# A change to a kernel

A Trainium2 kernel in Tile. Each change is traced through the code before it is run; then its result is given, and at the end why.

## The inputs

From the reference program:

~~~python
D_MODEL = 1024
BATCH = 1
SEQ = 1024
DEPTH = 1
CHUNK = 64
Q_BLOCK = 128
MLA_WIDTH = D_MODEL // 2
MLA_V_DIM = 64
MLA_HEADS = MLA_WIDTH // MLA_V_DIM
MLA_QK_NOPE = 64
MLA_QK_ROPE = 32
MLA_Q_RANK = D_MODEL // 4
MLA_KV_RANK = D_MODEL // 8
ROPE_THETA = 10000.0
GDN_WIDTH = D_MODEL // 4
GDN_HEAD_DIM = 64
GDN_HEADS = GDN_WIDTH // GDN_HEAD_DIM
GDN_CONV = 4
POOL_WIDTH = D_MODEL - MLA_WIDTH - GDN_WIDTH
POOL_WINDOWS = (2, 4, 8, 16)
POOL_GROUPS = 4
POOL_GROUP_DIM = POOL_WIDTH // POOL_GROUPS
MIX_WIDTH = MLA_WIDTH + GDN_WIDTH + POOL_WIDTH
IN_SIZES = (MLA_Q_RANK, MLA_KV_RANK, MLA_QK_ROPE, GDN_WIDTH, GDN_WIDTH, GDN_WIDTH, GDN_WIDTH, GDN_HEADS, GDN_HEADS, POOL_WIDTH)
IN_PROJ_DIM = sum(IN_SIZES)
N_GROUPS = 4
EXPERTS_PER_GROUP = 8
N_EXPERTS = N_GROUPS * EXPERTS_PER_GROUP
TOP_K = 2
EXPERT_FF = D_MODEL // 4
MOE_BLOCK = 128
DEEPNORM_ALPHA = (2 * DEPTH) ** 0.25
DEEPNORM_BETA = (8 * DEPTH) ** -0.25
LN_EPS = 1e-5
RMS_EPS = 1e-6
F32 = jnp.float32
def setup_inputs(seed=0):
    out = dict(first_inputs(seed))
    for name, value in second_inputs(seed + 1).items():
        if name != "x":
            out[name + "_2"] = value
    return out
def setup_inputs(seed=0):
    import zlib
    import numpy as np
    out = dict(_drawn_inputs(seed))
    spreads = {}
    factors = {'mla_q_norm': 8.0,
     'mla_kv_norm': 6.065,
     'gdn_out_norm': 3.46,
     'pool_scale': 3.654,
     'router_b_group': 8.0,
     'router_b_expert': 8.0,
     'ffn1_norm_2': 2.93,
     'mix_norm_2': 4.642,
     'na_rpb_2': 8.0,
     'ssm_lam_re_2': 64.0,
     'ssm_lam_im_2': 18.203,
     'ssm_log_dt_2': 18.929,
     'ssm_b_re_2': 35.968,
     'ssm_b_im_2': 37.375,
     'ssm_c_re_2': 35.597,
     'ssm_c_im_2': 35.936,
     'ssm_glu_b_2': 64.0,
     'ffn2_norm_2': 3.345,
     'ple_norm_2': 51.744}
    for name, (base, spread) in spreads.items():
        noise = np.random.default_rng([zlib.crc32(name.encode()), seed]).standard_normal(out[name].shape)
        drawn = base * np.exp(spread * noise) if base else spread * noise
        out[name] = __import__('jax').numpy.asarray(drawn.astype(out[name].dtype))
    for name, factor in factors.items():
        out[name] = (out[name] * factor).astype(out[name].dtype)
    return out
~~~

## The kernel

This version passes the check below. Parts that the changes do not touch are left out, as marked.

~~~python
import itertools
import math
from contextlib import ExitStack
import numpy as np
import concourse.bass as bass
import concourse.tile as tile
from concourse import mybir
from concourse._compat import with_exitstack
import concourse._compat as _compat
def _quiet(msg, *args, **kwargs):
    pass
_compat.warn_once_per_call_stack = _quiet
_compat.log.warn_once_per_call_stack = _quiet
F32 = mybir.dt.float32
F32R = mybir.dt.float32r
BF16 = mybir.dt.bfloat16
I32 = mybir.dt.int32
AF = mybir.ActivationFunctionType
ALU = mybir.AluOpType
AX = mybir.AxisListType
PSUM = bass.MemoryType.PSUM
DRAM = bass.MemoryType.DRAM
D = 1024
T = 1024
NH = 512
HEADS = 8
NEG = -1.0e30
ALPHA = 2.0 ** 0.25
LN_EPS = 1e-5
RMS_EPS = 1e-6
# ... lines 31 to 33 left out
    same = (p[:, None] // 64) == (p[None, :] // 64)
# ... lines 35 to 85 left out
VEC = {}
def _vec(name, width):
    VEC[name] = (sum(w for _, w in VEC.values()), width)
# ... lines 89 to 92 left out
NVEC = sum(w for _, w in VEC.values())
# ... lines 94 to 98 left out
    def put(name, a):
        s, w = VEC[name]
        v[:, s:s + w] = a
# ... lines 102 to 181 left out
    o["w2_out"] = ctile(np.asarray(x["w_out_2"])[0])
# ... lines 183 to 190 left out
def kernel_body(ctx: ExitStack, tc: tile.TileContext, I, C, out, taps=None, stop=99):
    nc = tc.nc
    taps = taps or {}
    sb = ctx.enter_context(tc.tile_pool(name="sb", bufs=1))
    pp = ctx.enter_context(tc.tile_pool(name="pp", bufs=1, space=PSUM))
    dr = ctx.enter_context(tc.tile_pool(name="dr", bufs=1, space=DRAM))
    def unit(tag, bufs):
        return lambda name="u", dt=F32: sb.tile([128, NH], dt, name=name, tag=tag, bufs=bufs)
    tA, tB, tC, tD, tE, tW = (unit(n, k) for n, k in (("A", 26), ("B", 16), ("C", 8), ("D", 10), ("E", 8), ("W", 12)))
    def raw(name="raw", cols=1024):
        return sb.tile([128, cols], F32, name=name, tag="raw", bufs=3)
    def tmp(name="tmp"):
        return sb.tile([128, NH], F32, name=name, tag="tmp", bufs=4)
    def tmpG(name="tmpG"):
        return sb.tile([128, NH], F32, name=name, tag="tmpG", bufs=2)
    def sub(name):
        return sb.tile([128, 1024], F32, name=name, tag="sub", bufs=2)
    def bank(tag, bufs):
        return lambda name="b": pp.tile([128, NH], F32, name=name, tag=tag, bufs=bufs)
    bkA, bkP, bkB = bank("bA", 3), bank("bP", 3), bank("bB", 2)
    def small(cols, name, dt=F32, bufs=2):
        return sb.tile([128, cols], dt, name=name, tag=f"s_{name}", bufs=bufs)
    def const(cols, name, dt=F32):
        return sb.tile([128, cols], dt, name=name)
    def late(cols, name):
        return sb.tile([128, cols], F32, name=name, tag="late", bufs=1)
    def tap(name, dst, src):
        if name in taps:
            nc.sync.dma_start(dst(taps[name]), src)
# ... lines 220 to 224 left out
    ident, run64, tot0, tot1, strict, lowerT, ropesel, before = (sqm(i) for i in range(8))
    ones = const(128, "ones")
    nc.vector.memset(ones, 1.0)
    def vec(name, j, w=1):
        s = VEC[name][0]
        return vecs[:, s + j:s + j + w]
    half = lambda h: slice(h * NH, (h + 1) * NH)
    def hilo(hi, lo, src):
        nc.scalar.copy(hi, src)
        nc.vector.tensor_sub(lo, src, hi.bitcast(F32))
    def mm3(ps, wh, wl, xh, xl, s, e):
        nc.tensor.matmul(ps, wh, xh, start=s, stop=False)
        nc.tensor.matmul(ps, wh, xl, start=False, stop=False)
        nc.tensor.matmul(ps, wl, xh, start=False, stop=e)
    class W2:
        def __init__(self, src, cols, alloc=None, eng=None, stage=None):
            r = (stage or raw)("raw")
            (eng or nc.sync).dma_start(r[:, :cols], src)
            self.parts = []
            for s in range(0, cols, NH):
                n = min(NH, cols - s)
                hi, lo = (alloc or tW)("wh", F32R), (alloc or tW)("wl", F32R)
                hilo(hi[:, :n], lo[:, :n], r[:, s:s + n])
                self.parts.append((hi, lo))
        def __call__(self, a, n):
            hi, lo = self.parts[a // NH]
            a %= NH
            return hi[:, a:a + n], lo[:, a:a + n]
    def rstd_rows(ps_ms, n, dim, eps):
        x = small(n, f"rx{n}", bufs=2 if n < 8 else 1)
        nc.vector.tensor_scalar(x, ps_ms, 1.0 / dim, eps, op0=ALU.mult, op1=ALU.add)
        s = small(n, f"rs{n}", bufs=2 if n < 8 else 1)
        nc.scalar.activation(s, x, AF.Sqrt)
        r = small(n, f"rr{n}", bufs=2 if n < 8 else 1)
        nc.vector.reciprocal(r, s)
        nc.vector.tensor_mul(s, r, r)
        nc.vector.tensor_mul(s, s, x)
        nc.vector.tensor_scalar(s, s, -0.5, 1.5, op0=ALU.mult, op1=ALU.add)
        nc.vector.tensor_mul(r, r, s)
        return r
    def sum_squares(srcs, bank):
        acc = tmp("acc")
        for i, s in enumerate(srcs):
            if i == 0:
                nc.scalar.activation(acc, s, AF.Square)
            else:
                t = tmp("sqt")
                nc.scalar.activation(t, s, AF.Square)
                nc.vector.tensor_add(acc, acc, t)
        for j in range(4):
            nc.tensor.matmul(bank[:, j:j + 1], acc[:, j * 128:(j + 1) * 128], ones[:, 0:1], start=True, stop=True)
    def bcast_rows(cols, bank):
        for j in range(4):
            nc.tensor.matmul(bank[:, j * 128:(j + 1) * 128], cols[:, j:j + 1].to_broadcast([128, 128]), ident,
                             start=True, stop=True)
    def rms_bcast(srcs, dim, alloc=bkA):
        b = alloc("ssq")
        sum_squares(srcs, b)
        r = rstd_rows(b[:, 0:4], 4, dim, RMS_EPS)
        b2 = alloc("rst")
        bcast_rows(r, b2)
        return b2
    cact = const(8, "cact")
    nc.scalar.activation(cact, vec("c", 0, 8), AF.Silu)
    def mod_sums(c0, alloc):
        acc = [alloc("macc") for _ in range(2)]
        for k in range(8):
            r = raw()
            nc.sync.dma_start(r, I["w_mod"][k * 128:(k + 1) * 128, c0:c0 + 1024])
            for s in range(2):
                if k == 0:
                    nc.vector.tensor_scalar_mul(acc[s], r[:, half(s)], cact[:, k:k + 1])
                else:
                    nc.vector.scalar_tensor_tensor(acc[s], r[:, half(s)], cact[:, k:k + 1], acc[s],
                                                   op0=ALU.mult, op1=ALU.add)
        return acc
    xt = {}
    def load_x(t, alloc=tB):
        a, b = alloc("x0"), alloc("x1")
        nc.scalar.dma_start(a, I["x"][t * 128:(t + 1) * 128, 0:512])
        nc.scalar.dma_start(b, I["x"][t * 128:(t + 1) * 128, 512:1024])
        return a, b
# ... lines 307 to 334 left out
    def proj_fm(j, h, w):
        b = bkA()
        for k in range(8):
            mm3(b, *w(k * 128, 128), *hT[k, h], k == 0, k == 7)
        return b
    def w_in_tile(j):
        return W2(I["w_in_fm"][j].rearrange("p k f -> p (k f)"), 1024)
# ... lines 342 to 413 left out
    yT = dr.tile([D, T], F32, name="yT")
    def store_yT(row, h, ps, scale=None, alloc=tmp):
        y = alloc("yo")
        if scale is None:
            nc.scalar.copy(y, ps)
        else:
            nc.scalar.mul(y, ps, scale)
        nc.sync.dma_start(yT[row * 128:(row + 1) * 128, half(h)], y)
        tap("yT", lambda a: a[row * 128:(row + 1) * 128, half(h)], y)
# ... lines 423 to 527 left out
        hi, lo = ckn[t // 4]
# ... lines 529 to 535 left out
    d_blk = dr.tile([3, 128, 1024], F32, name="d_blk")
    d_qk = dr.tile([8, 128, NH], F32, name="d_qk")
    d_kq = dr.tile([8, 128, NH], F32, name="d_kq")
    Am, m1 = {}, {}
    for t in range(8):
# ... lines 541 to 564 left out
        X, E = tA("X"), tA("E")
# ... lines 566 to 568 left out
        nc.scalar.activation(E, E, AF.Exp, scale=-1.0)
# ... lines 570 to 640 left out
    S, S_ = {}, late(512, "S")
# ... lines 642 to 706 left out
    SPLIT = {1: [1], 2: [2], 3: [3], 4: [4], 5: [3, 2], 6: [3, 3], 7: [4, 3], 8: [4, 4]}
    ym, hq, P_, cur = {}, {}, {}, {}
    def head_in(hd):
        w = W2(I["w_qk"][hd], 320)
        qT, kT = {}, {}
        for h in range(2):
# ... lines 713 to 721 left out
            kT[h] = kr[hd % 2, h]
            hilo(kT[h][0][0:64, :], kT[h][1][0:64, :], b[0:64, :])
        hq[hd] = qT, kT, small(8, "rsum")
    def scores(hd, qb):
# ... lines 726 to 729 left out
        for n in SPLIT[qb + 1]:
            b = bkA("sc")
            c = 0
            while c < n:
                kk = k0 + c
                m = min(n - c, 4 - kk % 4)
                kh, kl = (a[:, (kk % 4) * 128:(kk % 4 + m) * 128] for a in kT[kk // 4])
                mm3(b[:, c * 128:(c + m) * 128], qh, ql, kh, kl, True, kk + m < qb + 1)
                c += m
            k0 += n
            banks.append((b, n))
        b, n = banks[-1]
        nc.tensor.matmul(b[:, n * 128 - 64:n * 128], mrow[0:1, 0:128], mrow[0:1, 128:192], start=False, stop=True)
        mx = small(2, "mx", bufs=4)
        for i, (b, n) in enumerate(banks):
            nc.vector.tensor_reduce(mx[:, i:i + 1], b[:, 0:n * 128], axis=AX.X, op=ALU.max)
        if len(banks) == 2:
            nc.vector.tensor_max(mx[:, 0:1], mx[:, 0:1], mx[:, 1:2])
        nb = small(1, "nb", bufs=4)
        nc.vector.tensor_scalar_mul(nb, mx[:, 0:1], -scale)
        sm = small(2, "sm", bufs=4)
        P = []
        for i, (b, n) in enumerate(banks):
            p_ = tE("P")
            nc.scalar.activation(p_[:, 0:n * 128], b[:, 0:n * 128], AF.Exp, bias=nb, scale=scale, accum_out=sm[:, i:i + 1])
            P.append((p_, n))
        if len(banks) == 2:
            nc.vector.tensor_add(sm[:, 0:1], sm[:, 0:1], sm[:, 1:2])
        nc.vector.reciprocal(rsum[:, qb:qb + 1], sm[:, 0:1])
        P_[hd, qb] = P
    def weigh(hd, qb):
        kk = 0
        bo = cur["bo"]
        for i, (p_, n) in enumerate(P_.pop((hd, qb))):
            b = bkP("pt")
            for c in range(n):
                nc.tensor.transpose(b[:, c * 128:(c + 1) * 128], p_[:, c * 128:(c + 1) * 128], ident)
            pt = tE("PT")
            if (qb + i) % 2:
                nc.scalar.copy(pt[:, 0:n * 128], b[:, 0:n * 128])
# ... lines 770 to 775 left out
    def head_out(hd):
        bo, rsum = cur["bo"], hq.pop(hd)[2]
        if hd % 2 == 0:
            cur["ym"] = [tE("ym") for h in range(2)]
        ym = cur["ym"]
        for h in range(2):
# ... lines 782 to 790 left out
    modrows = dr.tile([4, 1024], F32, name="modrows")
    def mod_row(i):
        acc = sub("macc")
        for k in range(8):
            r = raw()
            nc.sync.dma_start(r, I["w_mod"][k * 128:(k + 1) * 128, 2048 + i * 1024:3072 + i * 1024])
            if k == 0:
                nc.vector.tensor_scalar_mul(acc, r, cact[:, k:k + 1])
            else:
                nc.vector.scalar_tensor_tensor(acc, r, cact[:, k:k + 1], acc, op0=ALU.mult, op1=ALU.add)
        bm = sub("bm")
        nc.sync.dma_start(bm[0:1, :], I["rows"][i:i + 1, :])
        for h in range(2):
# ... lines 804 to 809 left out
    LEAD = 1
# ... lines 811 to 827 left out
    def brow(src, i, alloc):
        if alloc is sub:
            a = sub("row")
            nc.scalar.dma_start(a, src[i:i + 1, :].to_broadcast([128, 1024]))
            return [a[:, half(h)] for h in range(2)]
        a = [alloc("row") for _ in range(2)]
        for h in range(2):
            nc.scalar.dma_start(a[h], src[i:i + 1, half(h)].to_broadcast([128, NH]))
        return a
    wo = [W2(I["w_out"][k * 128:(k + 1) * 128, :], 1024, (tW, tW, tW, tC, tC, tD, tD, tE)[k]) for k in range(8)]
    gt1, lg = brow(modrows, 0, sub), brow(I["rows"], 4, sub)
    sc2, sh2, lb = brow(modrows, 2, tE), brow(modrows, 1, tE), brow(I["rows"], 5, tA)
    yt = {}
    wr = late(288, "wr")
# ... lines 842 to 847 left out
    def layer_norm(r, g, b, outs):
        st = small(12, "st")
        for h in range(2):
            nc.vector.bn_stats(st[:, h * 6:(h + 1) * 6], r[h])
        mv = small(2, "mv")
        nc.vector.bn_aggr(mv, st.rearrange("p (h c) -> p h c", h=2))
        rs = rstd_rows(mv[:, 1:2], 1, 1.0, LN_EPS)
        for h in range(2):
            nc.vector.tensor_scalar(outs[h], r[h], mv[:, 0:1], rs, op0=ALU.subtract, op1=ALU.mult)
            nc.vector.tensor_mul(outs[h], outs[h], g[h])
            nc.gpsimd.tensor_add(outs[h], outs[h], b[h])
    h2d = [dr.tile([T, NH], F32, name=f"h2d{n}") for n in range(2)]
    r1d = [dr.tile([T, NH], F32, name=f"r1d{n}") for n in range(2)]
    bl = bkB("bl")
    def load_yt(h, ks):
        for k in ks:
            yt[k, h] = W2(yT[k * 128:(k + 1) * 128, half(h)], NH, tA)
    def load_xr(t):
        xr = raw("xr")
        nc.scalar.dma_start(xr, I["x"][t * 128:(t + 1) * 128, :])
        return xr
# ... lines 869 to 871 left out
    for t in range(8):
        xr = xr_next
        x1 = [tB("x1") for _ in range(2)]
        for n in range(2):
            b = bkA()
            for k in range(8):
                yh, yl = yt[k, t // 4]((t % 4) * 128, 128)
                mm3(b, yh, yl, *wo[k](n * NH, NH), k == 0, k == 7)
            u = tmp("u")
            nc.vector.tensor_mul(u, b, gt1[n])
            nc.vector.scalar_tensor_tensor(xr[:, half(n)], xr[:, half(n)], ALPHA, u, op0=ALU.mult, op1=ALU.add)
# ... lines 883 to 886 left out
        layer_norm([xr[:, half(h)] for h in range(2)], lg, lb, x1)
        h2 = [tD("h2") for _ in range(2)]
        for h in range(2):
            tap("x1", lambda a: a[t * 128:(t + 1) * 128, half(h)], x1[h])
# ... lines 891 to 896 left out
        for h in range(2):
            b = bkP()
            for k in range(4):
                nc.tensor.transpose(b[:, k * 128:(k + 1) * 128], h2[h][:, k * 128:(k + 1) * 128], ident)
            hT_ = tmp("h2T")
            nc.scalar.copy(hT_, b)
            for k in range(4):
# ... lines 904 to 908 left out
    pages, room = [], [0]
    def ctile(name, cols, dt=F32):
        if dt != F32:
            return const(cols, name, dt)
        if room[0] < cols:
            pages.append(tE("page"))
            room[0] = NH
        room[0] -= cols
        return pages[-1][:, NH - room[0] - cols:NH - room[0]]
    v3 = lambda a, n: a.rearrange("p (t c) -> p t c", t=8)
    V = nc.vector
    L = ctile("L", 288)
    V.tensor_add(v3(L, 36), v3(bl[:, 0:288], 36), br[:, None, :].to_broadcast([128, 8, 36]))
    L3 = v3(L, 36)
    def first_max(z, n, name):
        m, d, o, q = ctile(name + "m", 8), ctile(name + "d", 8 * n), ctile(name + "o", 8 * n), ctile(name + "q", 8)
        V.tensor_reduce(m, z, axis=AX.X, op=ALU.max)
        V.tensor_sub(v3(d, n), z, m[:, :, None].to_broadcast([128, 8, n]))
        V.tensor_scalar(o, d, 0.0, None, op0=ALU.is_equal)
        V.tensor_mul(v3(o, n), v3(o, n), desc8[:, None, 8 - n:8].to_broadcast([128, 8, n]))
        V.tensor_reduce(q, v3(o, n), axis=AX.X, op=ALU.max)
        V.tensor_tensor(v3(o, n), v3(o, n), q[:, :, None].to_broadcast([128, 8, n]), op=ALU.is_equal)
        return m, d, o
    _, gd, og = first_max(L3[:, :, 0:4], 4, "g")
    gp = ctile("gp", 8)
    nc.scalar.activation(gd, gd, AF.Exp)
    V.tensor_reduce(gp, v3(gd, 4), axis=AX.X, op=ALU.add)
# ... lines 936 to 942 left out
    m1_, _, o1 = first_max(v3(sel, 8), 8, "e")
    V.scalar_tensor_tensor(sel, o1, NEG, sel, op0=ALU.mult, op1=ALU.add)
    m2_, _, o2 = first_max(v3(sel, 8), 8, "f")
# ... lines 946 to 953 left out
    O = [tE(f"O{a}") for a in range(2)]
    for a, o in enumerate((o1, o2)):
        for g in range(4):
            V.tensor_mul(v3(O[a][:, 0:256], 32)[:, :, g * 8:(g + 1) * 8], v3(o, 8),
                         v3(og, 4)[:, :, g:g + 1].to_broadcast([128, 8, 8]))
    A_, Sx = tE("A_"), tE("Sx")
    V.tensor_add(A_[:, 0:256], O[0][:, 0:256], O[1][:, 0:256])
    V.memset(Sx[:, 0:32], 0.0)
# ... lines 962 to 971 left out
    V.tensor_scalar(xb, cnt, 128.0, None, op0=ALU.is_gt)
    for j in range(2, 8):
        V.scalar_tensor_tensor(xb, cnt, 128.0 * j, xb, op0=ALU.is_gt, op1=ALU.add)
    V.tensor_tensor_scan(xend, zero, xb, 0.0, op0=ALU.mult, op1=ALU.add)
# ... lines 976 to 980 left out
    for a in range(2):
        pm, p_, e_ = tE("pm"), ctile(f"pos{a}", 8), ctile(f"ex{a}", 8)
        sf, ov, xo = const(8, f"slotf{a}"), ctile(f"ov{a}", 8), ctile(f"xo{a}", 8)
        V.tensor_mul(pm[:, 0:256], O[a][:, 0:256], bp[:, 0:256])
# ... lines 985 to 989 left out
        V.scalar_tensor_tensor(xo, xo, 31.0, e_, op0=ALU.add, op1=ALU.subtract)
        V.tensor_scalar(ov, p_, 128.0, None, op0=ALU.is_ge)
        V.tensor_mul(xo, xo, ov)
        V.tensor_add(e_, e_, xo)
        V.scalar_tensor_tensor(sf, e_, 128.0, p_, op0=ALU.mult, op1=ALU.add)
        pos.append(p_)
        slotf.append(sf)
    bt = bkB("bt")
    for t in range(8):
        for a in range(2):
            R = tmp("R")
# ... lines 1001 to 1004 left out
    def slot_rows(ps, n, src, dst):
        f = small(n, f"sr{n}")
        V.tensor_scalar(src, ps, -1.0, 0.0, op0=ALU.add, op1=ALU.max)
        V.tensor_scalar(f, ps, 0.5, beyond, op0=ALU.is_lt, op1=ALU.mult)
        V.scalar_tensor_tensor(dst, ps, -1.0, f, op0=ALU.add, op1=ALU.add)
# ... lines 1010 to 1012 left out
    XMAX = 15
    gt2 = brow(modrows, 3, tE)
    def expert_block(rows, weights, dst, ws):
        xg = [tE("xg") for _ in range(2)]
        for n in range(2):
            nc.gpsimd.indirect_dma_start(out=xg[n], out_offset=None, in_=h2d[n],
                                         in_offset=bass.IndirectOffsetOnAxis(ap=rows, axis=0))
        wg, wu = weights("moe_w_gate", tA), weights("moe_w_up", tB)
        xT = []
        for h in range(2):
            b = bkB()
            for k in range(4):
                nc.tensor.transpose(b[:, k * 128:(k + 1) * 128], xg[h][:, k * 128:(k + 1) * 128], ident)
            hi, lo = tC("xTh", F32R), tC("xTl", F32R)
            hilo(hi, lo, b)
            xT.append((hi, lo))
        b = bkA()
        for i, w in enumerate((wg, wu)):
            for k in range(8):
                c = slice((k % 4) * 128, (k % 4 + 1) * 128)
                mm3(b[:, i * 256:(i + 1) * 256], xT[k // 4][0][:, c], xT[k // 4][1][:, c], *w[k // 4]((k % 4) * 256, 256),
                    k == 0, k == 7)
        a_ = tmp("a")
        nc.scalar.activation(a_[:, 0:256], b[:, 0:256], AF.Silu)
        V.tensor_mul(a_[:, 0:256], a_[:, 0:256], b[:, 256:512])
        wd = weights("moe_w_down", tW)
        b = bkB()
        for f in range(2):
            nc.tensor.transpose(b[:, f * 128:(f + 1) * 128], a_[:, f * 128:(f + 1) * 128], ident)
        ah, al = tD("ah", F32R), tD("al", F32R)
        hilo(ah[:, 0:256], al[:, 0:256], b[:, 0:256])
        for n in range(2):
            b = bkP()
            for f in range(2):
                c = slice(f * 128, (f + 1) * 128)
                mm3(b, ah[:, c], al[:, c], *wd[f](n * NH, NH), f == 0, f == 1)
            y = tD("y")
            V.scalar_tensor_tensor(y, b, ws, gt2[n], op0=ALU.mult, op1=ALU.mult)
            nc.gpsimd.indirect_dma_start(out=r1d[n], out_offset=bass.IndirectOffsetOnAxis(ap=dst, axis=0), in_=y,
                                         in_offset=None, bounds_check=T - 1, oob_is_err=False, compute_op=ALU.add)
    def expert_weights(e):
        return lambda n_, al: [W2(I[n_][bass.ds(e * 128, 128), i * 1024:(i + 1) * 1024], 1024, al, stage=next(stages))
                               for i in range(2)]
    stages = itertools.cycle((raw, sub, raw, sub, raw))
    for e in range(32):
        expert_block(table[:, e:e + 1], expert_weights(e), dest[:, e:e + 1], wslot[:, e:e + 1])
# ... lines 1059 to 1062 left out
    with tc.For_i(0, nc.values_load(nextra[0:1, 0:1], min_val=0, max_val=XMAX)) as ik:
        t_ = tmpG("xe")
        V.tensor_scalar(t_[:, 0:32], xend, kx, None, op0=ALU.is_le)
        V.tensor_reduce(xrow, t_[:, 0:32], axis=AX.X, op=ALU.add)
# ... lines 1067 to 1069 left out
        for t in range(8):
            for a in range(2):
                R = tmp("R")
# ... lines 1073 to 1082 left out
        expert_block(xrows, expert_weights(xe), xdest, xws)
    lg, lb = brow(I["rows"], 6, tE), brow(I["rows"], 7, tE)
    rT, hn1 = {}, []
    ms2 = const(16, "ms2")
    for h in range(2):
        x2 = {}
        for t in range(4 * h, 4 * h + 4):
            xr = raw("xr2")
            for n in range(2):
                (nc.sync, nc.scalar)[n].dma_start(xr[:, half(n)], r1d[n][t * 128:(t + 1) * 128, :])
            x2[t] = [tB("x2") for _ in range(2)]
            layer_norm([xr[:, half(n)] for n in range(2)], lg, lb, x2[t])
            for n in range(2):
# ... lines 1096 to 1100 left out
        bcast_rows(rstd_rows(ms, 4, D, RMS_EPS), rb)
        hn1.append([])
        for k in range(8):
            b = (bkA, bkP)[k % 2]()
            for t in range(4 * h, 4 * h + 4):
                nc.tensor.transpose(b[:, (t % 4) * 128:(t % 4 + 1) * 128], x2[t][k // 4][:, (k % 4) * 128:(k % 4 + 1) * 128], ident)
            rT[k, h] = (tC if k < 4 else tD)("rT")
            nc.scalar.copy(rT[k, h], b)
            t_ = tmp("hn")
            V.scalar_tensor_tensor(t_, rT[k, h], vec("ffn1", k), rb, op0=ALU.mult, op1=ALU.mult)
            al = tA if h * 16 + 2 * k < 26 else tE
            hi, lo = al("hnh", F32R), al("hnl", F32R)
            hilo(hi, lo, t_)
            hn1[h].append((hi, lo))
    if stop <= 4:
        return
    def norm_split(r, g, h):
        rb = rms_bcast([r[k, h] for k in range(8)], D, bkB)
        o = []
        for k in range(8):
            t_ = tmp("hn")
            V.scalar_tensor_tensor(t_, r[k, h], vec(g, k), rb, op0=ALU.mult, op1=ALU.mult)
            al = tA if h * 16 + 2 * k < 26 else tE
            hi, lo = al("hnh", F32R), al("hnl", F32R)
            hilo(hi, lo, t_)
            o.append((hi, lo))
        return o
    def w_rows(src, f, alloc=None):
        r = raw()
        nc.sync.dma_start(r, src[f * 128:(f + 1) * 128, :])
        if f % 2 == 0 and alloc is None:
            hi = sb.tile([128, 1024], F32R, name="wdh", tag="sub", bufs=2)
            lo = sb.tile([128, 1024], F32R, name="wdl", tag="sub", bufs=2)
            hilo(hi, lo, r[:, 0:1024])
            return lambda a: (hi[:, a:a + 128], lo[:, a:a + 128])
        t_ = [[al(nm, F32R) for al in ((alloc, alloc) if alloc else (tD, tE))] for nm in ("wdh", "wdl")]
        for i in range(2):
            hilo(t_[0][i], t_[1][i], r[:, half(i)])
        return lambda a: tuple(t_[j][a // NH][:, a % NH:a % NH + 128] for j in range(2))
    def feed_forward(i, r, actp, hn):
        name = f"ffn{i}"
        act = {}
        def weights(f, alloc=None):
            return [W2(I[name + c][f].rearrange("p k f -> p (k f)"), 1024, al) for c, al in (("_g", None), ("_u", alloc))]
        def gate_up(f, ws, h):
            bg, bu = bkA("bg"), bkA("bu")
            for b, w in zip((bg, bu), ws):
                for k in range(8):
                    mm3(b, *w(k * 128, 128), *hn[h][k], k == 0, k == 7)
            a_ = tmp("sg")
            nc.scalar.activation(a_, bg, AF.Silu)
            V.tensor_mul(a_, a_, bu)
            act[f, h] = (actp("ah", F32R), actp("al", F32R))
            hilo(*act[f, h], a_)
        def down(w, fs, hs=(0, 1)):
            for h in hs:
                for d in range(8):
                    b = bkP()
                    for n, f in enumerate(fs):
                        mm3(b, *w[n](d * 128), *act[f, h], n == 0, n == len(fs) - 1)
                    V.scalar_tensor_tensor(r[d, h], b, 0.5, r[d, h], op0=ALU.mult, op1=ALU.add)
        ws = weights(0), weights(1, lambda nm, dt: actp("ah", dt))
        for f, h in ((0, 0), (1, 0), (0, 1), (1, 1)):
            gate_up(f, ws[f], h)
        def rows(fs, alloc=None):
            return [w_rows(I[name + "_d"], f, alloc) for f in fs]
        for f in range(2, 22):
            ws = weights(f)
            for h in range(2):
                gate_up(f, ws, h)
            if f % 2 and f < 21:
                down(rows([f - 3, f - 2]), [f - 3, f - 2])
        last = [(fs, rows(fs, al)) for fs, al in (([18, 19], None), ([20, 21], tW))]
        for h in range(2):
            for fs, w in last:
                down(w, fs, (h,))
    feed_forward(1, rT, tB, hn1)
    if stop <= 5:
        for (k, h), r in rT.items():
            tap("h3T", lambda a: a[k * 128:(k + 1) * 128, half(h)], r)
        return
    class Pages:
        def __init__(self, alloc):
            self.alloc, self.room = alloc, 0
        def __call__(self, cols):
            if self.room < cols:
                self.page, self.room = self.alloc("page"), NH
            self.room -= cols
            return self.page[:, NH - self.room - cols:NH - self.room]
    TWO_PI = 2.0 * math.pi
    MAGIC = 12582912.0
    f32 = lambda v: float(np.float32(v))
    def dexp(pg, x):
        n, r, q, ni = pg(32), pg(32), pg(32), pg(32)
        V.tensor_scalar(r, x, -87.0, 88.0, op0=ALU.max, op1=ALU.min)
        V.tensor_scalar(n, r, 1.0 / math.log(2.0), None, op0=ALU.mult)
        V.tensor_scalar(n, n, MAGIC, None, op0=ALU.add)
        V.tensor_scalar(n, n, MAGIC, None, op0=ALU.subtract)
        V.scalar_tensor_tensor(r, n, -0.693359375, r, op0=ALU.mult, op1=ALU.add)
        V.scalar_tensor_tensor(r, n, 2.12194440e-4, r, op0=ALU.mult, op1=ALU.add)
        V.tensor_scalar(q, r, 1.0 / 5040.0, None, op0=ALU.mult)
        for c in (720.0, 120.0, 24.0, 6.0, 2.0, 1.0):
            V.scalar_tensor_tensor(q, q, 1.0 / c, r, op0=ALU.add, op1=ALU.mult)
        V.tensor_scalar(q, q, 1.0, None, op0=ALU.add)
        V.tensor_scalar(n, n, 127.0, None, op0=ALU.add)
        V.tensor_copy(ni.bitcast(I32), n)
        V.tensor_scalar(ni.bitcast(I32), ni.bitcast(I32), 23, None, op0=ALU.logical_shift_left)
        V.tensor_mul(q, q, ni)
        return q
    def reduce_angle(pg, b):
        n, r = pg(32), pg(32)
        V.tensor_scalar(n, b, 1.0 / TWO_PI, None, op0=ALU.mult)
        V.tensor_scalar(n, n, MAGIC, None, op0=ALU.add)
        V.tensor_scalar(n, n, MAGIC, None, op0=ALU.subtract)
        hi = 6.28125
        mid = f32(np.float32(np.round((TWO_PI - hi) * 2 ** 20) / 2 ** 20))
        lo = TWO_PI - hi - mid
        V.scalar_tensor_tensor(r, n, -hi, b, op0=ALU.mult, op1=ALU.add)
        V.scalar_tensor_tensor(r, n, -mid, r, op0=ALU.mult, op1=ALU.add)
        V.scalar_tensor_tensor(r, n, -lo, r, op0=ALU.mult, op1=ALU.add)
        return r
    PI_ = 3.1415925
    halfpi = const(1, "halfpi")
    V.memset(halfpi, math.pi / 2)
    def sincos(pg, b):
        r, s_, c_ = reduce_angle(pg, b), pg(32), pg(32)
        V.tensor_scalar(r, r, -PI_, PI_, op0=ALU.max, op1=ALU.min)
        nc.scalar.activation(s_, r, AF.Sin)
        nc.scalar.activation(c_, r, AF.Abs)
        nc.scalar.activation(c_, c_, AF.Sin, scale=-1.0, bias=halfpi)
        return r, s_, c_
    d_mi = dr.tile([8, 2, 128, NH], F32, name="d_mi")
    d_cr = dr.tile([8, 2, 128, NH], F32, name="d_cr")
    d_ph = dr.tile([8, 2, 128, NH], F32, name="d_ph")
    d_kd = dr.tile([32, 16, 15, 16], F32, name="d_kd")
    r8s = const(32, "r8s")
    def ssm_prepare():
        pg = Pages(tB)
        dt_ = dexp(pg, vec("log_dt", 0, 32))
        lr, li, a_, b_ = pg(32), vec("lam_im", 0, 32), pg(32), pg(32)
# ... lines 1241 to 1244 left out
        ang, sn, cn = sincos(pg, b_)
        PR, PIm = (tD(n_)[:, 0:288] for n_ in ("pow_re", "pow_im"))
        w_ = lambda a, j: a[:, j * 32:(j + 1) * 32]
        V.memset(w_(PR, 0), 1.0)
# ... lines 1249 to 1273 left out
        V.tensor_scalar(u, a_, 8.0, None, op0=ALU.mult)
        V.tensor_copy(r8s, dexp(pg, u))
        V.tensor_scalar(u, ang, 8.0, None, op0=ALU.mult)
# ... lines 1277 to 1279 left out
        for i in range(2):
            b, c = tD("ssmb"), tD("ssmc")
            nc.sync.dma_start(b, I["ssm_b"][i])
            nc.sync.dma_start(c, I["ssm_c"][i])
            Bt.append(b)
            Ct.append(c)
        n16 = lambda a: a.rearrange("p (n i) -> p n i", i=16)
        bc = lambda a: a[:, :, None].to_broadcast([128, 32, 16])
        Bb = [tD("bbar") for _ in range(2)]
        x_ = tmpG("x_")
        V.tensor_mul(n16(Bb[0]), n16(Bt[0]), bc(kre))
        V.tensor_mul(n16(x_), n16(Bt[1]), bc(kim))
# ... lines 1292 to 1296 left out
    def ssm_block(st, dirn, blk, kt):
        PR, PIm, Bb, Ct, _ = st
# ... lines 1299 to 1304 left out
        def cmul(re, im, a, b, pr, pi, neg):
            x_ = tmpG("x_")
            eng = nc.gpsimd
            eng.tensor_mul(v4(re), mt(a), pr)
            eng.tensor_mul(v4(x_), mt(b), pi)
            eng.tensor_sub(re, re, x_)
            eng.tensor_mul(v4(im), mt(a), pi)
            eng.tensor_mul(v4(x_), mt(b), pr)
            if neg:
                V.scalar_tensor_tensor(im, im, -1.0, x_, op0=ALU.mult, op1=ALU.subtract)
            else:
                V.tensor_add(im, im, x_)
        M = [tB("M") for _ in range(2)]
# ... lines 1318 to 1324 left out
        R = [tB("CR") for _ in range(2)]
# ... lines 1326 to 1334 left out
        for i in range(2):
            b = bkB()
            for j in range(4):
                nc.tensor.transpose(b[:, j * 128:(j + 1) * 128], M[i][:, j * 128:(j + 1) * 128], ident)
            m_ = tB("mi")
            nc.scalar.copy(m_, b)
            nc.sync.dma_start(d_mi[n, i], m_)
        cim = tmpG("cim")
        V.tensor_scalar(cim[:, 0:64], Ct[1][:, q0 * 16:(q0 + 4) * 16], -1.0, None, op0=ALU.mult)
        bb = (bkB("bk0"), bkB("bk1"))
        for j in range(4):
            for g in range(2):
                r = slice(g * 64, g * 64 + 64)
                o_ = bb[g][:, j * 16:(j + 1) * 16]
                nc.tensor.matmul(o_, M[0][r, j * 128:(j + 1) * 128], Ct[0][r, (q0 + j) * 16:(q0 + j + 1) * 16],
                                 start=True, stop=False)
                nc.tensor.matmul(o_, M[1][r, j * 128:(j + 1) * 128], cim[r, j * 16:(j + 1) * 16], start=False, stop=True)
        for g in range(2):
            k_ = kt.rearrange("p (n g o) -> p n g o", g=2, o=16)[:, blk * 4:blk * 4 + 4, g, :]
            V.tensor_copy(k_, bb[g][:, 0:64].rearrange("p (n o) -> p n o", o=16))
    def ssm_angles(turn, dirn, blk):
        q0, n = dirn * 16 + blk * 4, dirn * 4 + blk
        ph, pn = tB("ph"), tmpG("pn")
        v3_ = lambda a: a.rearrange("p (n c) -> p n c", n=4)
        V.tensor_mul(v3_(ph), iota[:, None, :].to_broadcast([128, 4, 128]), turn[:, q0:q0 + 4, None].to_broadcast([128, 4, 128]))
        V.tensor_scalar(pn, ph, MAGIC, None, op0=ALU.add)
        V.tensor_scalar(pn, pn, MAGIC, None, op0=ALU.subtract)
        V.tensor_sub(ph, ph, pn)
        nc.scalar.activation(pn, ph, AF.Abs)
        nc.scalar.activation(ph, ph, AF.Sin, scale=2.0 * PI_)
        nc.scalar.activation(pn, pn, AF.Sin, scale=-2.0 * PI_, bias=halfpi)
        nc.sync.dma_start(d_ph[n, 0], pn)
        nc.sync.dma_start(d_ph[n, 1], ph)
    def ssm_taps(kt):
        z = tmpG("lag0")
        nc.gpsimd.memset(z[96:128, :], 0.0)
        nc.sync.dma_start(z[112:128, :], kt[1][0:16, :])
        V.tensor_add(kt[0][96:128, :], kt[0][96:128, :], z[96:128, :])
        dd, ey = tmpG("dd"), small(16, "ey", bufs=1)
        nc.sync.dma_start(dd[96:128, :], I["ssm_d"][0:1, :].to_broadcast([32, NH]))
        nc.sync.dma_start(ey[96:128, :], C["eye16"])
        g3 = lambda a: a[96:128, :].rearrange("p (g o) -> p g o", o=16)
        V.tensor_mul(g3(dd), g3(dd), ey[96:128, None, :].to_broadcast([32, 32, 16]))
        V.tensor_add(kt[0][96:128, :], kt[0][96:128, :], dd[96:128, :])
        kd = d_kd.rearrange("g i l o -> l i g o")
        for s_ in range(8):
            src = kt[0][s_ * 16:(s_ + 1) * 16, :].rearrange("p (g o) -> p g o", o=16)
            nc.sync.dma_start(kd[s_], src)
            if s_:
                src = kt[1][s_ * 16:(s_ + 1) * 16, :].rearrange("p (g o) -> p g o", o=16)
                nc.sync.dma_start(kd[7 + s_], src)
    un = [norm_split(rT, "mix", h) for h in range(2)]
    r_d = dr.tile([D, T], F32, name="r_d")
    for (k, h), r in rT.items():
        nc.sync.dma_start(r_d[k * 128:(k + 1) * 128, half(h)], r)
        tap("h3T", lambda a: a[k * 128:(k + 1) * 128, half(h)], r)
    qk_d = dr.tile([1024, T], F32, name="qk_d")
    s_d = dr.tile([NH, 8, 128], F32, name="s_d")
    g_d = dr.tile([2048, T], F32, name="g_d")
    def proj2(src, j, h, w):
        b = bkA()
        for k in range(8):
            mm3(b, *w(k * 128, 128), *un[h][k], k == 0, k == 7)
        return b
    wv2 = [W2(I["w2_v"][k * 128:(k + 1) * 128, :], NH, tB) for k in range(8)]
    v2 = {}
    for t in range(8):
        b = bkA()
        c = slice((t % 4) * 128, (t % 4 + 1) * 128)
        for k in range(8):
            hi, lo = un[t // 4][k]
            mm3(b, hi[:, c], lo[:, c], *wv2[k](0, NH), k == 0, k == 7)
        v2[t] = tC("v2")
        nc.scalar.copy(v2[t], b)
    st = ssm_prepare()
    kt = [tD("taps") for _ in range(2)]
    blocks = [(dirn, blk) for dirn in range(2) for blk in range(4)]
    for dirn, blk in blocks:
        ssm_angles(st[4], dirn, blk)
    for j in range(4):
        w = W2(I["w2_s"][j].rearrange("p k f -> p (k f)"), 1024)
        for h in range(2):
            b = proj2("s", j, h, w)
            y = tmp("sp")
            nc.scalar.copy(y.rearrange("p (s c) -> p s c", s=8), b.rearrange("p (c s) -> p s c", s=8))
            nc.sync.dma_start(s_d[j * 128:(j + 1) * 128, :, h * 64:(h + 1) * 64], y.rearrange("p (s c) -> p s c", s=8))
    for j in range(8):
        dirn, blk = blocks[j]
        ssm_block(st, dirn, blk, kt[dirn])
        w = W2(I["w2_qk"][j].rearrange("p k f -> p (k f)"), 1024)
        for h in range(2):
            b = proj2("qk", j, h, w)
            y = tmp("qp")
            nc.scalar.copy(y, b)
            nc.sync.dma_start(qk_d[j * 128:(j + 1) * 128, half(h)], y)
    ssm_taps(kt)
    for j in range(16):
        w = W2(I["w2_gate"][j].rearrange("p k f -> p (k f)"), 1024)
        for h in range(2):
            b = proj2("g", j, h, w)
            y = tmp("gp")
            nc.scalar.activation(y, b, AF.Sigmoid)
            nc.sync.dma_start(g_d[j * 128:(j + 1) * 128, half(h)], y)
    s5T = dr.tile([NH, T], F32, name="s5T")
    g4 = lambda a: a.rearrange("p (n c) -> p n c", n=4)
    yq = {}
    for q in range(4):
        U, Tq = [], []
        for i in range(2):
            u_ = tA("U")
            src = s_d[(q * 8 + i * 4) * 16:(q * 8 + i * 4 + 4) * 16].rearrange("(g i) s c -> s i g c", i=16)
            for s_ in range(8):
                nc.sync.dma_start(g4(u_)[s_ * 16:(s_ + 1) * 16], src[s_])
            U.append(u_)
            t_ = tA("Tq")
            kd = d_kd[q * 8 + i * 4:q * 8 + i * 4 + 4].rearrange("g i l o -> i g (l o)")
            for s_ in range(8):
                nc.sync.dma_start(g4(t_)[s_ * 16:(s_ + 1) * 16], kd[:, :, s_ * 16:s_ * 16 + 128])
            Tq.append(t_)
        X = {}
        for dirn in range(2):
# ... lines 1456 to 1473 left out
            z = [tA("zre"), tA("zim")]
            x_ = tmpG("x_")
            V.tensor_mul(g4(z[0]), rev(bi[0]), g4(cs[0]))
            V.tensor_mul(g4(x_), rev(bi[1]), g4(cs[1]))
            V.tensor_add(z[0], z[0], x_)
            x_ = tmpG("x_")
            V.tensor_mul(g4(z[1]), rev(bi[1]), g4(cs[0]))
            V.tensor_mul(g4(x_), rev(bi[0]), g4(cs[1]))
# ... lines 1482 to 1488 left out
            for o_, p_, m_, op in ((xr_, 0, 1, ALU.subtract), (xi_, 1, 0, ALU.add)):
                x_, y_ = tmpG("x_"), tA("y_")
                nc.gpsimd.tensor_mul(x_, z[p_], cs[0])
                V.tensor_mul(y_, z[m_], cs[1])
# ... lines 1493 to 1498 left out
        by = (bkB("ye"), bkB("yo"))
# ... lines 1500 to 1517 left out
    naT = dr.tile([NH, T], F32, name="naT")
    cm = const(64, "cm")
    nc.scalar.dma_start(cm, C["colmask"])
    nm32, nm = tmp("nm32"), const(320, "nm", BF16)
    nc.scalar.dma_start(nm32[0:2, 0:320], C["namask"])
    V.tensor_copy(nm[0:2, :], nm32[0:2, 0:320])
    hq2, P2, cur2 = {}, {}, {}
    def na_head_in(hd):
        q_, kh_, kl_ = {}, {}, {}
        for nm_, row in (("q", hd * 64), ("k", 512 + hd * 64)):
            r = raw("na")
            for i in range(2):
                nc.sync.dma_start(r[i * 64:(i + 1) * 64, 0:T], qk_d[row:row + 64, :])
            for h in range(2):
                if nm_ == "q":
                    q_[h] = tB("qs", F32R)
                    nc.scalar.copy(q_[h], r[:, half(h)])
                    V.tensor_sub(q_[h][64:128, :], r[64:128, half(h)], q_[h][64:128, :].bitcast(F32))
                else:
                    kh_[h], kl_[h] = tB("kh", F32R), tB("kl", F32R)
                    hilo(kh_[h], kl_[h], r[:, half(h)])
        bt_ = sub("bt")
        nc.sync.dma_start(bt_, I["na_bt"][hd])
        b3 = bt_.rearrange("p (d c) -> p d c", d=16)
# ... lines 1542 to 1545 left out
    def na_scores(hd, i):
# ... lines 1547 to 1550 left out
        for n in ((3, 2) if mid else (4,)):
# ... lines 1552 to 1566 left out
            k0 += n
            banks.append((b, n))
        mx, nb, sm = small(2, "mx", bufs=4), small(1, "nb", bufs=4), small(2, "sm", bufs=4)
        P, off = [], NA_D0[i] * 64
        for j, (b, n) in enumerate(banks):
            p_ = tD("P2")
            V.scalar_tensor_tensor(p_[:, 0:n * 128], b[:, 0:n * 128], 0.125, bt_[:, off:off + n * 128],
                                   op0=ALU.mult, op1=ALU.add)
            V.tensor_reduce(mx[:, j:j + 1], p_[:, 0:n * 128], axis=AX.X, op=ALU.max)
            off += n * 128
            P.append((p_, n))
        if mid:
            V.tensor_max(mx[:, 0:1], mx[:, 0:1], mx[:, 1:2])
# ... lines 1580 to 1586 left out
    def na_weigh(hd, i):
        bo, kk = cur2["bo"], NA_K0[i]
        total, done = sum(n for _, n in P2[hd, i]), 0
        for j, (p_, n) in enumerate(P2.pop((hd, i))):
            b = bkP("pt")
            for c in range(n):
                nc.tensor.transpose(b[:, c * 128:(c + 1) * 128], p_[:, c * 128:(c + 1) * 128], ident)
            pt = tD("PT2")
            (nc.scalar.copy if (i + j) % 2 else V.tensor_copy)(pt[:, 0:n * 128], b[:, 0:n * 128])
            for c in range(n):
# ... lines 1597 to 1599 left out
    def na_head_out(hd):
        bo, rsum = cur2["bo"], hq2.pop(hd)[4]
        if hd % 2 == 0:
            cur2["ym"] = [tD("ym2") for h in range(2)]
        ym = cur2["ym"]
        for h in range(2):
# ... lines 1606 to 1608 left out
        if hd % 2 == 1:
            for h in range(2):
                b = bkP()
                for q in range(4):
                    nc.tensor.transpose(b[:, q * 128:(q + 1) * 128], ym[h][:, q * 128:(q + 1) * 128], ident)
                y = tmp("yo2")
                nc.scalar.copy(y, b)
                nc.sync.dma_start(naT[(hd // 2) * 128:(hd // 2 + 1) * 128, half(h)], y)
# ... lines 1617 to 1632 left out
    for q in range(4):
        for th in range(2):
# ... lines 1635 to 1639 left out
            ysp[q, th] = (tA("yh", F32R), tA("yl", F32R))
            hilo(*ysp[q, th], yf[q, th])
    for j in range(4):
        w = W2(I["glu_w"][j].rearrange("p k f -> p (k f)"), NH, tE)
        yn = raw("yn")
        for th in range(2):
            b = bkB()
            for q in range(4):
                mm3(b, *w(q * 128, 128), *ysp[q, th], q == 0, q == 3)
            sg = tmpG("sg")
            nc.scalar.activation(sg, b, AF.Sigmoid, bias=vec("glu_b", j))
            dst = yn[:, 0:T].rearrange("p (c s) -> p s c", s=8)[:, (4 if th == 0 else 0):(8 if th == 0 else 4)][:, ::-1]
            V.tensor_mul(dst, g4(sg), g4(yf[j, th]))
        nc.sync.dma_start(s5T[j * 128:(j + 1) * 128, :], yn[:, 0:T])
        tap("s5T", lambda a: a[j * 128:(j + 1) * 128, :], yn[:, 0:T])
    nas = {}
    for k in range(4):
        nas["a", k] = W2(naT[k * 128:(k + 1) * 128, :], T, tB)
        nas["s", k] = W2(s5T[k * 128:(k + 1) * 128, :], T, tC if k < 2 else tD)
    ms = {}
    for d in range(8):
        wa = W2(I["w_attn_out"][d].rearrange("p k f -> p (k f)"), NH)
        ws = W2(I["w_ssm_out"][d].rearrange("p k f -> p (k f)"), NH)
        gr = {}
        for i, br_ in enumerate("as"):
            gr[br_] = raw("gr")
            nc.scalar.dma_start(gr[br_][:, 0:T], g_d[i * 1024 + d * 128:i * 1024 + (d + 1) * 128, :])
        for h in range(2):
            m_, x_ = tmp("m"), tmp("m2")
            for br_, w, o_ in (("a", wa, m_), ("s", ws, x_)):
                b = bkA()
                for k in range(4):
                    mm3(b, *w(k * 128, 128), *nas[br_, k](h * NH, NH), k == 0, k == 3)
                V.tensor_mul(o_, b, gr[br_][:, half(h)])
            V.tensor_add(m_, m_, x_)
            al = tA if h * 16 + 2 * d < 26 else tE
            ms[d, h] = (al("mh", F32R), al("ml", F32R))
            hilo(*ms[d, h], m_)
    r2 = {}
    def mix_out(d, h, w, rr):
        b = bkP()
        for k in range(8):
            mm3(b, *w(k * 128, 128), *ms[k, h], k == 0, k == 7)
        r2[d, h] = tB("r2")
        V.tensor_add(r2[d, h], rr[h], b)
        tap("h4T", lambda a: a[d * 128:(d + 1) * 128, half(h)], r2[d, h])
    def mix_in(d):
        w = W2(I["w2_out"][d].rearrange("p k f -> p (k f)"), 1024)
        rr = [tmpG("rr") for _ in range(2)] if d < 5 else [tmp("rr") for _ in range(2)]
        for h in range(2):
            nc.scalar.dma_start(rr[h], r_d[d * 128:(d + 1) * 128, half(h)])
        return w, rr
    for d in range(5):
        m = mix_in(d)
        for h in range(2):
            mix_out(d, h, *m)
    m = [mix_in(d) for d in range(5, 7)]
    m.append((W2(I["w2_out"][7].rearrange("p k f -> p (k f)"), 1024), [sub("rr") for _ in range(1)]))
    nc.scalar.dma_start(m[2][1][0], r_d[896:1024, :])
    m[2] = (m[2][0], [m[2][1][0][:, half(h)] for h in range(2)])
    for h in range(2):
        for d in range(5, 8):
            mix_out(d, h, *m[d - 5])
    if stop <= 6:
        return
    feed_forward(2, r2, lambda name, dt: (tC if name == "ah" else tD)(name, dt), [norm_split(r2, "ffn2", h) for h in range(2)])
    if stop <= 7:
        for (k, h), r in r2.items():
            tap("h5T", lambda a: a[k * 128:(k + 1) * 128, half(h)], r)
        return
    pT = [W2(I["pT"][k * 128:(k + 1) * 128, :], T, tE) for k in range(2)]
    pj = {}
    for d in range(8):
        w = W2(I["ple_w_proj"][d].rearrange("p k f -> p (k f)"), 256)
        for h in range(2):
            b = bkA()
            for k in range(2):
                mm3(b, *w(k * 128, 128), *pT[k](h * NH, NH), k == 0, k == 1)
            pj[d, h] = (tC if d < 4 else tD)("pj")
            nc.scalar.copy(pj[d, h], b)
    hn = [norm_split(r2, "ple", h) for h in range(2)]
    def ple_gate(d, h, w):
        b = bkA()
        for k in range(8):
            mm3(b, *w(k * 128, 128), *hn[h][k], k == 0, k == 7)
        g_ = tmp("pg")
        nc.scalar.activation(g_, b, AF.Sigmoid)
        V.tensor_mul(g_, g_, pj[d, h])
        V.tensor_add(r2[d, h], r2[d, h], g_)
    ple_w = lambda d: W2(I["ple_w_gate"][d].rearrange("p k f -> p (k f)"), 1024)
    ws = [ple_w(d) for d in range(3)]
    for h in range(2):
        for d in range(3):
            ple_gate(d, h, ws[d])
    for d in range(3, 8):
        w = ple_w(d)
        for h in range(2):
            ple_gate(d, h, w)
    fn = brow(I["rows"], 8, sub)
    for t in range(8):
        c = slice((t % 4) * 128, (t % 4 + 1) * 128)
        ps = []
        ssq = small(2, "ssq2")
        for n in range(2):
            b = (bkP, bkB)[n]()
            for k in range(4):
                nc.tensor.transpose(b[:, k * 128:(k + 1) * 128], r2[4 * n + k, t // 4][:, c], ident)
            s_ = tmpG("sq")
            nc.scalar.activation(s_, b, AF.Square, accum_out=ssq[:, n:n + 1])
            ps.append(b)
        V.tensor_add(ssq[:, 0:1], ssq[:, 0:1], ssq[:, 1:2])
        rs = rstd_rows(ssq[:, 0:1], 1, D, RMS_EPS)
        o_ = raw("out")
        for n in range(2):
            V.scalar_tensor_tensor(o_[:, half(n)], ps[n], rs, fn[n], op0=ALU.mult, op1=ALU.mult)
        nc.sync.dma_start(out[0, t * 128:(t + 1) * 128, :], o_[:, 0:D])
def kernel(**inputs):
    import concourse.bacc as _bacc
    from concourse.bass_utils import run_bass_kernel_spmd as _run
    nc = _bacc.Bacc("TRN2", target_bir_lowering=False, num_devices=1)
    arrays = {"in_" + k: a for k, a in lay_out(inputs).items()}
    arrays.update({"const_" + k: a for k, a in shape_constants().items()})
    ap = {k: nc.dram_tensor(k, a.shape, mybir.dt.from_np(a.dtype), kind="ExternalInput").ap()
          for k, a in arrays.items()}
    out = nc.dram_tensor("out_0_dram", (1, T, D), F32, kind="ExternalOutput").ap()
# ... lines 1765 to 1770 left out
~~~

## The check

Each version is built for the chip and then run in the instruction-level simulator with its race detector on. The run must end, and the outputs must be finite and agree with the reference within bounds. A version can fail by a data race, a semaphore race, a deadlock, NaN or inf, wrong values, a read of memory that it has not written, or a refusal by the build. The simulator fills memory that was never written with NaN and refuses most reads of bytes that still belong to an earlier tile. Tile gives a tile its slot at its first write; tiles of one tag take their slots in the order in which the code first writes them, while other ready work may be reordered; a deadlock over slots is found when the kernel is built. The race detector takes semaphore waits and drains, with what follows from them, as order. Queue order serves between TensorE's matmuls and transposes, except in the row-tile case below; on another engine it does not order a compute instruction's write after an earlier compute instruction's read, whatever the distance. It also counts as data races, when nothing orders them, two engines on one PSUM bank and 32-partition quadrant, reads included; two matmuls from different row tiles of one tiling mode into one bank and quadrant; and two Pool instructions in which different Q7 cores both read or both write the same 16 partitions, the cores being counted from each operand's start partition. A wait on an engine's compute instruction covers its earlier compute instructions. Most reads of SBUF or PSUM bytes last written under another tensor's name are refused, padding included.

## Change 1, to the kernel above

~~~diff
--- before.py
+++ after.py
@@ -1137,7 +1137,7 @@
         for i in range(2):
             hilo(t_[0][i], t_[1][i], r[:, half(i)])
         return lambda a: tuple(t_[j][a // NH][:, a % NH:a % NH + 128] for j in range(2))
-    def feed_forward(i, r, actp, hn):
+    def feed_forward(i, r, actp, hn, after):
         name = f"ffn{i}"
         act = {}
         def weights(f, alloc=None):
@@ -1174,7 +1174,9 @@
         for h in range(2):
             for fs, w in last:
                 down(w, fs, (h,))
-    feed_forward(1, rT, tB, hn1)
+            after(h)
+    un = []
+    feed_forward(1, rT, tB, hn1, lambda h: un.append(norm_split(rT, "mix", h)))
     if stop <= 5:
         for (k, h), r in rT.items():
             tap("h3T", lambda a: a[k * 128:(k + 1) * 128, half(h)], r)
@@ -1383,7 +1385,6 @@
             if s_:
                 src = kt[1][s_ * 16:(s_ + 1) * 16, :].rearrange("p (g o) -> p g o", o=16)
                 nc.sync.dma_start(kd[7 + s_], src)
-    un = [norm_split(rT, "mix", h) for h in range(2)]
     r_d = dr.tile([D, T], F32, name="r_d")
     for (k, h), r in rT.items():
         nc.sync.dma_start(r_d[k * 128:(k + 1) * 128, half(h)], r)
@@ -1681,28 +1682,20 @@
         for k in range(8):
             mm3(b, *w(k * 128, 128), *ms[k, h], k == 0, k == 7)
         r2[d, h] = tB("r2")
-        V.tensor_add(r2[d, h], rr[h], b)
+        V.tensor_add(r2[d, h], rr, b)
         tap("h4T", lambda a: a[d * 128:(d + 1) * 128, half(h)], r2[d, h])
-    def mix_in(d):
-        w = W2(I["w2_out"][d].rearrange("p k f -> p (k f)"), 1024)
-        rr = [tmpG("rr") for _ in range(2)] if d < 5 else [tmp("rr") for _ in range(2)]
-        for h in range(2):
-            nc.scalar.dma_start(rr[h], r_d[d * 128:(d + 1) * 128, half(h)])
-        return w, rr
-    for d in range(5):
-        m = mix_in(d)
-        for h in range(2):
-            mix_out(d, h, *m)
-    m = [mix_in(d) for d in range(5, 7)]
-    m.append((W2(I["w2_out"][7].rearrange("p k f -> p (k f)"), 1024), [sub("rr") for _ in range(1)]))
-    nc.scalar.dma_start(m[2][1][0], r_d[896:1024, :])
-    m[2] = (m[2][0], [m[2][1][0][:, half(h)] for h in range(2)])
+    hn2, hn3 = [], []
     for h in range(2):
-        for d in range(5, 8):
-            mix_out(d, h, *m[d - 5])
+        for d in range(8):
+            w = W2(I["w2_out"][d].rearrange("p k f -> p (k f)"), 1024)
+            rr = tmpG("rr")
+            nc.scalar.dma_start(rr, r_d[d * 128:(d + 1) * 128, half(h)])
+            mix_out(d, h, w, rr)
+        hn2.append(norm_split(r2, "ffn2", h))
     if stop <= 6:
         return
-    feed_forward(2, r2, lambda name, dt: (tC if name == "ah" else tD)(name, dt), [norm_split(r2, "ffn2", h) for h in range(2)])
+    feed_forward(2, r2, lambda name, dt: (tC if name == "ah" else tD)(name, dt), hn2,
+                 lambda h: hn3.append(norm_split(r2, "ple", h)))
     if stop <= 7:
         for (k, h), r in r2.items():
             tap("h5T", lambda a: a[k * 128:(k + 1) * 128, half(h)], r)
@@ -1717,11 +1710,10 @@
                 mm3(b, *w(k * 128, 128), *pT[k](h * NH, NH), k == 0, k == 1)
             pj[d, h] = (tC if d < 4 else tD)("pj")
             nc.scalar.copy(pj[d, h], b)
-    hn = [norm_split(r2, "ple", h) for h in range(2)]
     def ple_gate(d, h, w):
         b = bkA()
         for k in range(8):
-            mm3(b, *w(k * 128, 128), *hn[h][k], k == 0, k == 7)
+            mm3(b, *w(k * 128, 128), *hn3[h][k], k == 0, k == 7)
         g_ = tmp("pg")
         nc.scalar.activation(g_, b, AF.Sigmoid)
         V.tensor_mul(g_, g_, pj[d, h])
~~~

### Trace

1. The hunks, in order.
- `feed_forward` gains the argument `after`; no buffer is touched.
- `after(h)` is called inside the last `for h` loop. `un` is now filled there by `norm_split(rT, "mix", h)`: tags A, E, tmp, bB.
- The later `un = [norm_split(...)]` is removed.
- `mix_out` takes one `rr` tile. The loop becomes h outer, d inner, with `W2` on tag W and `rr` on tmpG each trip. `norm_split(r2, "ffn2", h)` follows each half: tags A, E, B.
- `feed_forward(2, ...)` gets `hn2`, and `after` fills `hn3` with the "ple" norm.
- `hn` is removed and `ple_gate` reads `hn3`; the "ple" norm now precedes `pT` (tag E) and `pj` (tags C, D).

2. Placement of `norm_split` outputs. `al = tA if h * 16 + 2 * k < 26 else tE`. For h=0, k=0..7 gives 0..14, all on A: 16 tiles. For h=1, k=0..4 gives 16..24, on A: 10 tiles; k=5..7 gives 26, 28, 30, on E: 6 tiles. One full norm holds all 26 A slots and 6 of the 8 E slots until its last reader.

3. `after(h)` in feed_forward 1. Are A slots free for `un[0]`? `hn1` holds 26 A and 6 E tiles. Its last reader is `gate_up(21, ws, h)` in `for f in range(2, 22)`, which precedes the `last` loop and does not depend on `un`. All are released, so `un[0]` gets 16 A slots and `un[1]` gets 10 A and 6 E.
The odd-row weights: `rows([18, 19], None)` puts f=18 on two `sub` tiles and f=19 on 2 D plus 2 E tiles; `rows([20, 21], tW)` takes 8 W tiles. The two E tiles are first written while `hn1[1]` holds 6: 6 + 2 = 8. They are last read by `down(w, fs, (1,))`, before `after(1)`. Six more fit beside them in any case.
Values: `after(0)` reads `rT[k, 0]` after both `down` calls for h=0, and the h=1 calls write only `r[d, 1]`. The norm sees the finished half. The `tmp` tiles `acc`, `sqt`, `hn` are short-lived, and bB is unused inside `feed_forward`. This place closes.

4. The `r_d` stores and `un` readers are unchanged; only definitions of functions, the `halfpi` memset and `r8s` lie between the old and new positions of the norm. `proj2` reads `un[h][k]` with the same contents as before.

5. The new mix loop. `ms[d, h]` uses `al = tA if h * 16 + 2 * d < 26 else tE`, so `ms` holds 26 A and 6 E tiles. Trip h=0: d=0..7 each read `ms[k, 0]`, k=0..7, and write `r2[d, 0]` on B. After d=7 all 16 A tiles of `ms[., 0]` are released. Does `hn2[0]` fit? It needs 16 A; 16 are freed while `ms[0..4, 1]` keeps 10. It fits exactly, and the release depends only on matmuls written earlier.
Trip h=1: d=0..7 read `ms[k, 1]`, then release 10 A and 6 E, which `hn2[1]` takes: 16 + 10 = 26 on A, 6 on E.
Tag B: `nas["a", k]` holds 4 × 4 = 16 tiles, last read in the `ms` loop, so they are free; `r2` ends at 16 of 16. Tag W: 4 tiles per trip, 12 slots, each released after its own `mix_out`. `rr` is written by `nc.scalar.dma_start(rr, r_d[d * 128:(d + 1) * 128, half(h)])`, shape [128, 512], before `V.tensor_add(r2[d, h], rr, b)`; one SBUF and one PSUM input is legal on VectorE. For d=7, h=1 the source is rows 896:1024, columns 512:1024, in bounds. Nothing here fails.

6. `after(h)` in feed_forward 2. `hn2` is released after `gate_up(21, ., 1)`, as in step 3. `act` lies on C ("ah") and D ("al"). `hn3[0]` takes 16 A after `down` for h=0; `hn3[1]` takes 10 A and 6 E after `down` for h=1, with the two f=19 E tiles released by then. The values are the finished `r2` halves. From here `hn3[1][5..7]` hold 6 E slots, and their readers are the matmuls `mm3(b, *w(k * 128, 128), *hn3[h][k], ...)` in `ple_gate(d, 1, .)`, the last at d=7.

7. The block that now follows. `pT = [W2(I["pT"][k * 128:(k + 1) * 128, :], T, tE) for k in range(2)]`: `cols` = 1024, so each `W2` makes two (hi, lo) pairs, 4 E tiles, and the two make 8. In the passing order these 8 fill tag E alone, are released after the `pj` loop, and the "ple" norm then takes its 6. In the new order the six `hn3` tiles are written first in the code, so they get their slots first. Count: 6 held, 2 free, 8 wanted.
By hand: `pT[0]` part 0 hi and lo take slots 7 and 8. `pT[0]` part 1 hi needs a ninth slot. Can either holder release?
- `pT[0]` part 0 is read by `mm3(b, *w(k * 128, 128), *pT[k](h * NH, NH), ...)` for h=0 at every d=0..7. The group for d=0, h=0 also needs `pT[1]` part 0, at k=1, which is the fifth and sixth E tile of this block and has no slot. `pj[0, 0]` is never complete. On TensorE matmuls start in program order, as the Trainium skill page "TensorE: Matmul & The Clock Gate" states; even with free reordering by the scheduler, the k=0 matmuls of all eight d would need eight open `bkA` banks out of 3 to release part 0, and that would free only 2 slots, which go to `pT[0]` part 1 next.
- `hn3[1][5..7]` are released after `ple_gate(7, 1, w)`. Each `ple_gate` takes a `bkA` bank written after the `pj` banks in the code, 3 slots in all, and its bank and `g_` lead to `V.tensor_mul(g_, g_, pj[d, h])`, which needs `pj`. With `g_` on tmp (4 slots) and `pj` missing, at most a few of the 16 gates could start; d=7, h=1 is never reached.
The cycle: `pT[1]` waits for an E slot, the slot waits for `ple_gate(7, 1)`, that waits for banks and tmp slots behind `pj`, and `pj` waits for `pT[1]`.

8. Remaining places. `pj` on C and D (8 + 8 tiles) follows the release of `act` and is unchanged. `fn` on `sub` and the output loop are unchanged. No tag grows, so SBUF and PSUM totals stand. The call that could set `stop` is in lines left out of `kernel`; the default is 99. No added operand is illegal, and the removed blocks carried no explicit waits.

9. Weighing. Steps 3 to 6 close with exact slot counts. Step 7 needs 14 live tiles on tag E, which has 8, with a cycle that holds on every schedule. No other fault was found ahead of it. A deadlock over slots is found when the kernel is built, so the forecast is a deadlock at build time, at the `pT` tiles waiting on slots held by `hn3[1]`.

Verdict before the run: it deadlocks (chance of passing: 2 in 100).

### Result

The version deadlocked.

~~~text
DeadlockException: Deadlock detected!
Tile wh_30567 (needed by I-30569, InstTensorCopy from kernel.py::233) is waiting for a slot of tag 'E' of pool 'sb' (bufs=8); all of that tag's slots are held by hnh_30545, hnh_30551, hnh_30557, hnl_30546, hnl_30552, hnl_30558, wh_30563, wl_30564.
Tile raw_30749 (needed by I-30750, InstDMACopy from kernel.py::242) is waiting for a slot of tag 'raw' (without tag= or offset=, a tile's tag is its name) of pool 'sb' (bufs=3); all of that tag's slots are held by raw_30561, raw_30571, raw_30725.
Tile wh_30727 (needed by I-30729, InstTensorCopy from kernel.py::233) is waiting for a slot of tag 'W' of pool 'sb' (bufs=12); all of that tag's slots are held by wh_30583, wh_30607, wh_30631, wh_30655, wh_30679, wh_30703, wl_30584, wl_30608, wl_30632, wl_30656, wl_30680, wl_30704.
If the tiles on a line above must be live at the same time, raise bufs= for their tag or give some of them another tag.
  line 1757, in kernel: with tile.TileContext(nc) as tc:
~~~

## Trying a fix

Step 7 found this fault: wh_30567 is the ninth tile it counts, pT[0] part 1 hi. The six hnh/hnl holders are hn3[1][5..7], and wh_30563 and wl_30564 are part 0. pT needs eight slots outside E; tag W has twelve and no lasting holder there.

~~~diff
--- before.py
+++ after.py
@@ -1701,5 +1701,5 @@
             tap("h5T", lambda a: a[k * 128:(k + 1) * 128, half(h)], r)
         return
-    pT = [W2(I["pT"][k * 128:(k + 1) * 128, :], T, tE) for k in range(2)]
+    pT = [W2(I["pT"][k * 128:(k + 1) * 128, :], T, tW) for k in range(2)]
     pj = {}
     for d in range(8):
~~~

Tag W then holds 8 pT tiles and leaves 4. Each ple_w_proj trip needs 2, released by its own matmuls, so two trips fit at once. The 8 W tiles of rows([20, 21], tW) end with down, and the 12 ple_gate weights wait only for the pj loop. hn3[1] keeps its 6 E slots, and no tag grows. The remaining risk is a race or wrong values that the failed build hid, which looks small. Chance of passing: 93 in 100.

The patched version passed the check.

The patched version passed, so pT fits on tag W and the build no longer deadlocks. Neither race detector nor value check objected; it was not run on a chip. The patch cures the fault and keeps every part of the change. It gives up room on W: eight slots stay with pT through the pj loop, leaving four for weights there. The try is wrong that pT needs eight slots outside E: two slots of E are free, so six outside it are enough, and by this count leaving one pair on E would return two slots to W.

## Why change 1 failed

The rule is Tile's slot allocation: tiles of one tag get slots in the order of their first writes, and a slot returns only after its holder's last access, here its last reader. When every slot of the tag is held by a tile whose last reader depends on the tile that waits, none of them is ever released. In the kernel before the change, order protected these lines: pT had tag E to itself, and the "ple" norm, later in the code, took its E slots after pT released them.

On a chip. The build stops while the instructions are being ordered, so no program exists and nothing reaches a chip.

The trace in hindsight. Step 7 decided the case.

Step 1 is false in giving "tags A, E, B" for the "ffn2" norm: `norm_split` takes A, E, tmp and the PSUM tag bB, and tag B is taken by `r2` in `mix_out`.

Step 4 is false in saying that only function definitions, the `halfpi` memset and `r8s` lie between the two positions of the norm: the DRAM tiles `d_mi`, `d_cr`, `d_ph` and `d_kd` are declared there too, and they take no slot of tag A or E.

Step 8 took `stop` = 99 from the default, the call being left out; the message shows that the build passed the `stop <= 7` return. The patched version keeps the lines of steps 3 to 6, so those places closed without a slot deadlock in its build.

To carry over. When a change moves a producer of long-lived tiles earlier, count for each tag the tiles live across every block it now jumps over, including spill-over allocations such as `tA ... else tE`. If the tiles that such a block must keep live at one time, plus the moved ones, exceed `bufs`, and the moved tiles' last reader depends on that block, the slots deadlock.
